# A change to a kernel

A Trainium2 kernel in Tile. Each change is traced through the code before it is run; then its result is given, and at the end why.

## The inputs

From the reference program:

~~~python
D_MODEL = 1024
BATCH = 1
SEQ = 512
DEPTH = 2
N_GROUPS = 4
GROUP_WIDTH = D_MODEL // N_GROUPS
D_MIX = N_GROUPS * GROUP_WIDTH
HEAD_DIM = 64
CHUNK = 64
EPS = 1e-6
MASK_VALUE = -1e30
MIN_POS = 1e-30
HA = GROUP_WIDTH // HEAD_DIM
DK_A = HEAD_DIM
DV_A = HEAD_DIM
HB = GROUP_WIDTH // HEAD_DIM
DK_B = HEAD_DIM // 2
DV_B = HEAD_DIM
GLA_GATE_RANK = 16
GLA_GATE_NORMALIZER = 16.0
HC = GROUP_WIDTH // HEAD_DIM
MLA_Q_RANK = 256
MLA_KV_RANK = 128
MLA_NOPE = 64
MLA_ROPE = 32
MLA_V = HEAD_DIM
ROPE_THETA = 10000.0
Q_BLOCK = 128
HD = GROUP_WIDTH // HEAD_DIM
DK_D = HEAD_DIM
DV_D = HEAD_DIM
GDN_CONV = 4
D_FF = 2816
FFN_CONV = 3
IN_SPLITS = (
    HA * DK_A, HA * DK_A, HA * DV_A, HA * DV_A,
    HB * DK_B, HB * DK_B, HB * DV_B, GLA_GATE_RANK, HB * DV_B,
    MLA_Q_RANK, MLA_KV_RANK, MLA_ROPE,
    HD * DK_D, HD * DK_D, HD * DV_D, HD, HD, HD * DV_D,
)
D_IN = sum(IN_SPLITS)
N_A_LAYERS = DEPTH // 2
N_B_LAYERS = DEPTH - N_A_LAYERS
MAIN_W = (3 * D_MODEL) // 4
def setup_inputs(seed=0):
    out = dict(first_inputs(seed))
    for name, value in second_inputs(seed + 1).items():
        if name != "x":
            out[name + "_2"] = value
    return out
def setup_inputs(seed=0):
    import zlib
    import numpy as np
    out = dict(_drawn_inputs(seed))
    spreads = {}
    factors = {'mla_q_norm_g': 2.733,
     'mem_2': 2.969,
     'a_norm_2': 8.0,
     'a_q_norm_2': 8.0,
     'a_k_norm_2': 8.0,
     'a_lambda_q1_2': 8.0,
     'a_lambda_k1_2': 6.183,
     'a_lambda_k2_2': 5.481,
     'a_subln_2': 8.0,
     'kv_norm_2': 8.0,
     'b_norm_2': 8.0,
     'mem_norm_2': 8.0,
     'mem_w_kv_2': 2.918,
     'mem_q_norm_2': 8.0,
     'mem_k_norm_2': 8.0}
    for name, (base, spread) in spreads.items():
        noise = np.random.default_rng([zlib.crc32(name.encode()), seed]).standard_normal(out[name].shape)
        drawn = base * np.exp(spread * noise) if base else spread * noise
        out[name] = jnp.asarray(drawn.astype(out[name].dtype))
    for name, factor in factors.items():
        out[name] = (out[name] * factor).astype(out[name].dtype)
    return out
~~~

## The kernel

This version passes the check below. Parts that the changes do not touch are left out, as marked.

~~~python
# ... lines 1 to 4 stand in the diff
import concourse.tile as tile
from concourse import mybir
F32 = mybir.dt.float32
F32R = mybir.dt.float32r
U32 = mybir.dt.uint32
I32 = mybir.dt.int32
AF = mybir.ActivationFunctionType
ALU = mybir.AluOpType
AX = mybir.AxisListType
PSUM = bass.MemoryType.PSUM
S = 512
D = 1024
NT = S // 128
KT = D // 128
DFF = 2816
NF = DFF // 128
DIN = 3256
EPS = 1e-6
MASKV = -1e30
OFF = dict(aq=0, af=256, ai=512, ag=768, bq=1024, bk=1152, bv=1280, bc=1536, bg=1552,
           cq=1808, ckv=2064, ckr=2192, dq=2224, dk=2480, dv=2736, db=2992, da=2996, dz=3000)
LEVELS = (32, 16, 8, 4, 2, 1)
def shape_constants():
    p = np.arange(128)
    c = {}
    same = (p[:, None] // 64) == (p[None, :] // 64)
    c["ident"] = np.eye(128)
    c["gt"] = same & (p[:, None] > p[None, :])
    c["le"] = same & (p[:, None] <= p[None, :])
    r = p % 64
# ... lines 35 to 38 left out
    for m in LEVELS:
        lv.append(((r[:, None] // (2 * m)) == (i64[None, :] // (2 * m)))
                  & ((r[:, None] // m) % 2 == 0) & ((i64[None, :] // m) % 2 == 1))
    lv.append(r[:, None] == i64[None, :])
# ... lines 43 to 49 left out
    inv = (np.float32(10000.0) ** (-np.arange(0, 32, 2, dtype=np.float32) / np.float32(32))).astype(np.float32)
    ang = (np.arange(S, dtype=np.float32)[:, None] * inv[None, :]).astype(np.float64)
# ... lines 52 to 54 left out
    rope[96:112] = -np.sin(ang).T
    rope[112:128] = np.sin(ang).T
    c["rope"] = rope
    inv2 = (np.float32(500000.0) ** (-np.arange(0, 16, 2, dtype=np.float32) / np.float32(16))).astype(np.float32)
# ... lines 59 to 63 left out
    for k, v in c.items():
        off[k] = (o, v.shape[1])
        o += v.shape[1]
    arr = np.concatenate([np.asarray(v, np.float32) for v in c.values()], axis=1)
# ... lines 68 to 72 left out
def _offsets(items):
    off, o = {}, 0
    for k, n in items:
# ... lines 76 to 80 left out
def pack(I):
# ... lines 82 to 88 left out
    prow = np.concatenate([rows[k].reshape(-1, 128) for k, _ in _ROWS])
# ... lines 90 to 92 left out
    pbc = np.concatenate([bcs[k].reshape(-1) for k, _ in _BCS])
# ... lines 94 to 100 left out
def turn_parts(e):
    from decimal import Decimal, getcontext
# ... lines 103 to 112 left out
_P2 = _fixed(2 * math.pi - _P1, 2.0 ** -22)
PI2_PARTS = (_P1, _P2, 2 * math.pi - _P1 - _P2)
# ... lines 115 to 117 left out
def run(gen):
    for _ in gen:
        pass
def _aps(args, kw):
    return [a for a in list(args) + list(kw.values()) if hasattr(a, "tensor") and hasattr(a, "shape")]
def _free(ap):
    n = 1
    for v in ap.shape[1:]:
        n *= v
    return n
class Clocks:
    HOP = 0.15
    def __init__(self):
        self.T = {e: 0.0 for e in ("PE", "ACT", "DVE", "POOL", "DMA")}
        self.wrote, self.read, self.slots = {}, {}, {}
    def alloc(self, t, tag, bufs):
        name = t.tensor.name
        live = self.slots.setdefault(tag, [])
        at = 0.0
        if len(live) >= bufs:
            last = lambda n: max(self.wrote.get(n, (0, 0))[0], self.read.get(n, (0, 0))[0])
            old = min(live, key=last)
            live.remove(old)
            at = last(old) + self.HOP
        live.append(name)
        self.wrote[name] = (at, None)
    def cost(self, e, kind, outs, ins):
        n = max(_free(a) for a in outs + ins)
        if e == "PE":
            if kind == "transpose":
                return 0.105
            n = _free(ins[-1])
            return max(0.055, n / 2400) if ins[-1].dtype == F32R else max(0.085, n / 600)
        if e == "ACT":
            return 0.2 + 0.83e-3 * n
        if e == "DVE":
            return 0.15 + (0.52e-3 if kind in ("tensor_scalar", "tensor_copy", "memset") else 1.04e-3) * n
        if e == "POOL":
            return 0.2 + 2.2e-3 * n
        return 2.5
    def note(self, e, kind, args, kw):
        aps = _aps(args, kw)
        outs = [kw[k] for k in ("out", "accum_out") if kw.get(k) is not None] or [args[0]]
        ids = [id(o) for o in outs]
        ins = [a for a in aps if id(a) not in ids]
        if kw.get("op") == ALU.pow:
            d = 0.2 + 0.17 * _free(outs[0])
        else:
            d = self.cost(e, kind, outs, ins)
        at = 0.0 if e == "DMA" else self.T[e]
        after = lambda x: x[0] + (self.HOP if x[1] != e else 0.0)
        for a in ins + outs:
            if a.tensor.name in self.wrote:
                at = max(at, after(self.wrote[a.tensor.name]))
        for a in outs:
            if a.tensor.name in self.read and self.read[a.tensor.name][1] != e:
                at = max(at, after(self.read[a.tensor.name]))
        end = at + d
        if e != "DMA":
            self.T[e] = end
        for a in outs:
            self.wrote[a.tensor.name] = (end, e)
        for a in ins:
# ... lines 181 to 188 stand in the diff
    size = ps
    p0, e0 = divmod(ap.offset, ps)
    offs = [e0]
    run_ = 1
    rest = [(s, n) for s, n in dims[1:] if s and n > 1]
    rest.sort()
    if rest and rest[0][0] == 1:
        run_ = rest[0][1]
        rest = rest[1:]
        while rest and rest[0][0] == run_:
            run_ *= rest[0][1]
            rest = rest[1:]
    for s, n in rest:
        offs = [o + i * s for o in offs for i in range(n)]
    bits = (1 << run_) - 1
    m = 0
    for o in offs:
        m |= bits << o
    out = 0
    for g in range(p0 // 16, (p0 + pn + 15) // 16):
        out |= m << (g * size)
    return out
class Plan:
    def __init__(self, nc):
        self.nc = nc
        self.ops, self.acc, self.tags, self.tile_ops, self.masks = [], {}, {}, {}, {}
    def tile(self, t, tag, bufs):
        self.tags[t.tensor.name] = (tag, bufs)
        self.tile_ops[t.tensor.name] = []
    def mask(self, ap):
        key = (ap.tensor.name, ap.offset, tuple(ap.ap))
        if key not in self.masks:
            self.masks[key] = _mask(ap) if ap.tensor.name in self.tags else 1
        return self.masks[key]
    def add(self, eng, kind, fn, args, kw):
        op = Op()
        op.n, op.eng, op.kind, op.fn, op.args, op.kw = len(self.ops), eng, kind, fn, args, kw
        aps = _aps(args, kw)
        op.outs = [kw[k] for k in ("out", "accum_out") if kw.get(k) is not None]
        if "out" not in kw:
            op.outs.append(args[0])
        ids = [id(o) for o in op.outs]
        op.ins = [a for a in aps if id(a) not in ids]
        op.func = (kw.get("func") or args[2]) if kind == "activation" else None
        preds, op.tiles, op.new = {}, [], []
        for wr, lst in ((False, op.ins), (True, op.outs)):
            for a in lst:
                nm = a.tensor.name
                if nm in self.tile_ops:
                    if not self.tile_ops[nm]:
                        op.new.append(nm)
                    if nm not in op.tiles:
                        op.tiles.append(nm)
                        self.tile_ops[nm].append(op.n)
                if nm in self.skip:
                    continue
                m = self.mask(a)
# ... lines 246 to 263 stand in the diff
    def __getattr__(self, kind):
        f = getattr(self._e, kind)
        def call(*args, **kw):
            n = "DMA" if kind == "dma_start" else self._n
            self._p.add(n, kind, f, args, kw)
            self._c.note(n, kind, args, kw)
        return call
class Net:
    def __init__(self, ctx, tc, I, out, dbg=None, upto=None):
        self.tc, self.nc, self.I, self.out, self.dbg = tc, tc.nc, I, out, dbg
        self.upto = upto
        nc = tc.nc
        self.clk = Clocks()
        self.plan = Plan(nc)
        self.plan.skip = {a.tensor.name for a in I.values()} | {out.tensor.name}
        eng = lambda name, e: Engine(self.clk, self.plan, name, e)
        self.V, self.A, self.G = eng("DVE", nc.vector), eng("ACT", nc.scalar), eng("POOL", nc.gpsimd)
        self.PE, self.SP = eng("PE", nc.tensor), eng("DMA", nc.sync)
        self.n = 0
        pool = lambda name, bufs, **k: ctx.enter_context(tc.tile_pool(name=name, bufs=bufs, **k))
        self.pc = pool("pc", 1)
        self.bufs = {"h": 8, "p": 8, "w": 16}
        self.pools = {k: pool("p4" + k, n) for k, n in self.bufs.items()}
        self.p2_ = pool("p2", 10)
        self.pst = pool("pst", 31)
        self.pst4 = pool("pst4", 10)
        self.pwr = pool("pwr", 2)
        self.pwh = pool("pwh", 4)
        self.pwl = pool("pwl", 4)
        self.pps = {"A": pool("psA", 3, space=PSUM), "S": pool("psS", 3, space=PSUM), "D": pool("psD", 2, space=PSUM)}
# ... lines 294 to 297 left out
    def nm(self, s):
        self.n += 1
        return f"{s}{self.n}"
    def new(self, pool, bufs, shape, dt, tag, name):
        t = pool.tile(list(shape), dt, tag=tag, name=self.nm(name))
        self.clk.alloc(t, tag, bufs)
        self.plan.tile(t, tag, bufs)
        return t
    def when(self, *tiles):
        return max(self.clk.wrote[t.tensor.name][0] for t in tiles)
    def merge(self, *gens):
        live = [[0.0, g] for g in gens]
        while live:
            now = self.clk.T["PE"] + 0.3
# ... lines 312 to 314 left out
            free = [c for c in live if not callable(c[0])]
            ready = [c for c in free if c[0] <= now]
            c = ready[0] if ready else min(free, key=lambda c: c[0])
            try:
                at = next(c[1])
            except StopIteration:
                live.remove(c)
                continue
            if isinstance(at, list):
                i = live.index(c)
                live[i:i] = [[0.0, g] for g in at]
                at = 0.0
            c[0] = at
    def cst(self, shape, dt=F32, name="c"):
        n = self.nm(name)
        t = self.pc.tile(shape, dt, tag=n, name=n)
        self.plan.tile(t, n, 1)
        return t
    def p4(self, shape=(128, 1024), dt=F32, tag="w"):
        return self.new(self.pools[tag], self.bufs[tag], shape, dt, "p4" + tag, f"p4{tag}_")
    def p2(self, shape=(128, 512), dt=F32):
        return self.new(self.p2_, 10, shape, dt, "p2", "p2_")
    def st(self, shape, dt=F32):
        n = 1
        for v in shape[1:]:
            n *= v
        if n <= 16:
            return self.new(self.pst, 31, shape, dt, "st", "st_")
        return self.new(self.pst4, 10, shape, dt, "st4", "st4_")
    def ps(self, tag, shape=(128, 512)):
        return self.new(self.pps[tag], {"A": 3, "S": 3, "D": 2}[tag], shape, F32, "ps" + tag, f"ps{tag}_")
    def dump(self, name, ap):
        if self.dbg is not None and name in self.dbg:
            self.SP.dma_start(out=self.dbg[name], in_=ap)
    def mm(self, out, lhsT, rhs, start=True, stop=True):
        self.PE.matmul(out, lhsT, rhs, start=start, stop=stop)
    def tr(self, out, in_):
        k = in_.shape[0]
        p0 = in_.base_partition()
        self.PE.transpose(out, in_, self.ident[p0:p0 + k, p0:p0 + k])
    def tt(self, out, a, b, op, eng=None):
        (eng or self.V).tensor_tensor(out=out, in0=a, in1=b, op=op)
    def mul(self, out, a, b, eng=None):
        self.tt(out, a, b, ALU.mult, eng)
    def add(self, out, a, b, eng=None):
        self.tt(out, a, b, ALU.add, eng)
    def sub(self, out, a, b, eng=None):
        self.tt(out, a, b, ALU.subtract, eng)
    def ts(self, out, a, s1, op0, s2=None, op1=None, eng=None):
        kw = dict(out=out, in0=a, scalar1=s1, scalar2=s2, op0=op0)
        if op1 is not None:
            kw["op1"] = op1
        (eng or self.V).tensor_scalar(**kw)
# ... lines 368 to 373 left out
    def rstd(self, ss, n, plus=EPS):
        w = ss.shape[1]
# ... lines 376 to 378 left out
        self.G.tensor_tensor(out=r, in0=ms, in1=self.mhalf[:, 0:1].broadcast_to([128, w]), op=ALU.pow)
        return r
    def split(self, hi, lo, src, scale=None, eng=None):
        if scale is None:
            self.act(hi, src, AF.Copy)
            self.sub(lo, src, hi.bitcast(F32), eng)
# ... lines 385 to 391 left out
    def wkey(self, view):
        return view.tensor.name, view.offset, tuple(view.shape)
    def wload(self, view):
        if self.wkey(view) in self.ready_w:
            return self.ready_w.pop(self.wkey(view))
        sh = list(view.shape)
        raw = self.new(self.pwr, 2, sh, F32, "wr", "wr")
# ... lines 399 to 401 left out
        hi = self.new(self.pwh, 4, sh, F32R, "wh", "wh")
        lo = self.new(self.pwl, 4, sh, F32R, "wl", "wl")
# ... lines 404 to 414 left out
    def norm_tok(self, src, gb, dst, r=None):
        if r is None:
            ss = self.st([128, 1])
            self.act(dst, src, AF.Square, accum_out=ss)
# ... lines 419 to 421 left out
    def htiles(self, tag):
        return [[self.p4([128, 2, S], F32R, tag) for _ in range(KT // 2)] for _ in range(2)]
# ... lines 424 to 432 left out
    def next_norm(self, steps, grow, tag, tmp="w"):
# ... lines 434 to 436 left out
        for t, _ in enumerate(steps):
            xn = self.p4(tag=tmp)
            self.xr.append(self.norm_tok(self.xt[t], gb, xn))
            xns.append(xn)
# ... lines 441 to 449 left out
        ps = self.ps("A")
# ... lines 451 to 453 left out
    def fm_first(self, h, ws, rest):
        pss = [self.ps("A") for _ in ws]
# ... lines 456 to 463 left out
    def project(self, items):
        for i, (_, make) in enumerate(items):
            views = next((v for v, _ in items[i + 1:] if v), [])
# ... lines 467 to 476 left out
    def i_tm(self, h, Wv, N, evac, nt=NT, get=None, last=None):
        get = get or self.hp
        kk = 1 << ((1024 // N).bit_length() - 1)
        views = [Wv[:, k0:k0 + kk] for k0 in range(0, KT, kk)]
        def gen():
            ws = [[a.rearrange("p k s c -> p k (s c)") if len(a.shape) == 4 else a for a in self.wload(v)]
                  for v in views]
            for t in range(nt):
# ... lines 485 to 487 left out
                for k in range(KT):
                    w = ws[k // kk]
                    self.mm3(ps, get(h, k, t * 128, (t + 1) * 128), (w[0][:, k % kk, :], w[1][:, k % kk, :]),
# ... lines 491 to 493 left out
            if last:
                last()
        return views, gen
    def i_do(self, fn):
        def gen():
            r = fn()
            if hasattr(r, "__next__"):
                yield from r
            elif r is not None:
# ... lines 503 to 508 left out
    def setup(self):
        nc, I = self.nc, self.I
        cw = CONST_ARR.shape[1]
        cs = self.cst([128, cw], name="consts")
        self.K = {k: cs[:, o:o + w] for k, (o, w) in CONST_OFF.items()}
# ... lines 514 to 516 left out
        self.xt = [self.p4(tag="p") for _ in range(NT)]
# ... lines 518 to 523 left out
    def setup1(self):
        I, cs = self.I, self.cs
# ... lines 526 to 529 left out
        ps = self.ps("S")
# ... lines 531 to 534 left out
        self.col = lambda key, i: col(ROW_OFF[key] + i)
# ... lines 536 to 568 left out
        self.act(e, e, AF.Exp)
        s = self.st([128, 2])
        self.add(s, e[:, 0:2], e[:, 2:4])
        self.V.reciprocal(s, s)
# ... lines 573 to 590 left out
    def finish(self, o, gate, kt0, pst):
# ... lines 592 to 595 left out
        yield lambda: gate.get("done")
# ... lines 597 to 603 left out
    def cumulate(self, b):
        keep = self.p2()
        self.ts(keep.rearrange("p (c j) -> p c j", j=64), self.K["rst"].unsqueeze(1).broadcast_to([128, 8, 64]),
                1.0, ALU.mult, eng=self.G)
        for s in range(0, b.shape[1], S):
            self.V.tensor_tensor_scan(b[:, s:s + S], keep, b[:, s:s + S], 0.0, ALU.mult, ALU.add)
    def gate_done(self, T, f, g):
# ... lines 611 to 613 left out
        T["done"] = True
    def gla_core(self, q, k, b, v, dk, scale, out):
        W = q.shape[1]
# ... lines 617 to 628 left out
        def decays(m):
# ... lines 630 to 634 left out
            self.act(E, E, AF.Exp)
# ... lines 636 to 642 left out
        self.act(kd, kd, AF.Exp)
# ... lines 644 to 647 left out
        self.act(el, b3[:, :, 63], AF.Exp)
# ... lines 649 to 657 left out
        ps = self.ps("S")
# ... lines 659 to 667 left out
        for par in range(2):
# ... lines 669 to 674 left out
            us.append(ps)
# ... lines 676 to 684 left out
        for li in range(len(LEVELS)):
# ... lines 686 to 695 left out
            else:
                E = big()
                self.act(E, b, AF.Exp)
# ... lines 699 to 718 left out
        out.append(o)
    def hgrn_items(self, l, W, h, T):
# ... lines 721 to 724 left out
        def forget(j):
            def evac(ps):
                s = slice(j * S, (j + 1) * S)
                self.act(T["f"][:, s], ps, AF.Sigmoid)
                self.act(T["k"][:, s], ps, AF.Sigmoid, scale=-1.0)
            return evac
        def decay():
# ... lines 732 to 741 left out
            self.act(f, f, AF.Ln)
            self.act(f2, f2, AF.Ln, scale=2.0 ** 60)
# ... lines 744 to 746 left out
        into = lambda key: lambda t, ps: self.act(T[key][:, c(t)], ps, AF.Copy)
        return [self.i_do(start)] + \
            [self.i_fm(h, self.cols(W, OFF["af"] + j * 128, 128), forget(j)) for j in range(2)] + \
            [self.i_do(decay)] + \
            [self.i_fm(h, self.cols(W, OFF["aq"] + j * 128, 128),
                       lambda ps, j=j: self.act(T["q"][:, j * S:(j + 1) * S], ps, AF.Silu)) for j in range(2)] + \
            [self.i_tm(h, self.cols(W, OFF["ai"], 256), 256, into("v")),
             self.i_do(lambda: [self.hgrn_core(l, T)]),
             self.i_tm(h, self.cols(W, OFF["ag"], 256), 256, into("g"),
                       last=lambda: self.gate_done(T, AF.Sigmoid, self.hg[l]))]
# ... lines 757 to 761 left out
    def gla_items(self, l, W, h, T):
        def start():
            T["qk"], T["v"], T["gate"] = (self.p4(tag="p") for _ in range(3))
# ... lines 765 to 771 left out
            self.act(z, z, AF.Exp, scale=-1.0)
            self.act(z, z, AF.Ln, bias=1.0)
# ... lines 774 to 777 left out
        into = lambda key: lambda t, ps: self.act(T[key][:, c(t)], ps, AF.Copy)
        return [self.i_do(start)] + \
            [self.i_fm(h, self.cols(W, OFF["b" + key], 128), lambda ps, key=key: self.act(T[key], ps, AF.Copy))
             for key in "qk"] + \
            [self.i_tm(h, self.cols(W, OFF["bv"], 256), 256, into("v")),
             self.i_do(lambda: [self.gla_mix(l, T)]),
             self.i_tm(h, self.cols(W, OFF["bg"], 256), 256, into("gate"),
                       last=lambda: self.gate_done(T, AF.Silu, self.gg[l]))]
# ... lines 786 to 790 left out
    def small_w(self, l):
        raw = self.new(self.pwr, 2, [128, KT, 56], F32, "wr", "wr")
        self.SP.dma_start(out=raw, in_=self.I["wsm"][l].rearrange("(k p) n -> p k n", p=128))
        hi = self.new(self.pwh, 4, [128, KT, 128], F32R, "wh", "wh")
        lo = self.new(self.pwl, 4, [128, KT, 128], F32R, "wl", "wl")
# ... lines 796 to 809 left out
    def mm3s(self, ps, q, k, more=False):
# ... lines 811 to 813 left out
    def softmax(self, qT, kT, nk, scale, causal, s_out):
        ps = self.ps("S")
# ... lines 816 to 823 left out
        self.act(e[:, :nk], ps[:, :nk], AF.Exp, bias=nmx[:, 0:1], scale=scale, accum_out=s_out)
# ... lines 825 to 827 left out
        ps = self.ps("D")
# ... lines 829 to 838 left out
    def pipe(self, units, depth=2):
        held = []
        for first, second in units:
            held.append((second, first()))
            if len(held) > depth:
                sec, x = held.pop(0)
                sec(x)
            yield self.when(held[0][1]) if len(held) == depth else 0.0
        while held:
            sec, x = held.pop(0)
# ... lines 849 to 851 left out
    def mla_items(self, l, W, h, T):
        def start():
            T["cn"] = [self.p4([128, 2, 384]) for _ in range(2)]
        def low_rank(c0, n):
            def evac(t, ps):
                d = T["cn"][t // 2][:, t % 2, c0:c0 + n]
                ss = self.st([128, 1])
                self.act(d, ps, AF.Square, accum_out=ss)
# ... lines 860 to 863 left out
    def mla_proj(self, l, T):
        I = self.I
        cn2 = T["cn"]
        cn = [cn2[t // 2][:, t % 2, :] for t in range(NT)]
        cT = [self.p4([128, 2, S], F32R) for _ in range(3)]
        raw = self.new(self.pwr, 2, [128, 2, 4, 96], F32, "wr", "wr")
        self.SP.dma_start(out=raw, in_=I["mla_w_uq"][l].rearrange("(k p) (h c) -> p k h c", p=128, h=4))
        hi = self.new(self.pwh, 4, [128, 2, 4, 128], F32R, "wh", "wh")
        lo = self.new(self.pwl, 4, [128, 2, 4, 128], F32R, "wl", "wl")
# ... lines 873 to 876 left out
        raw = self.new(self.pwr, 2, [128, 4, 2, 64], F32, "wr", "wr")
        self.SP.dma_start(out=raw, in_=I["mla_w_ukv"][l].rearrange("p (h two d) -> p h two d", h=4, two=2))
        khi = self.new(self.pwh, 4, [128, 2, 4, 64], F32R, "wh", "wh")
        klo = self.new(self.pwl, 4, [128, 2, 4, 64], F32R, "wl", "wl")
# ... lines 881 to 892 left out
        qT = [self.p4([128, 2, S], F32R, "h") for _ in range(4)]
        kT = [self.p4([128, 2, S], F32R, "h") for _ in range(4)]
# ... lines 895 to 923 left out
    def mla_core(self, l, T):
# ... lines 925 to 927 left out
        for t in range(NT):
            nk = (t + 1) * 128
            box = {}
            for hd in range(4):
                def first(t=t, hd=hd, nk=nk, box=box):
# ... lines 933 to 955 left out
    def gdn_items(self, l, W, h, rest, T):
        outs = []
# ... lines 958 to 967 left out
        def first():
# ... lines 969 to 976 left out
        return [self.i_do(first)] + \
            [self.i_fm(h, views[c], lambda ps, c=c: conv(c, ps)) for c in range(2, 6)] + \
            [self.i_do(lambda: [self.gdn(l, outs, T)]),
             self.i_tm(h, self.cols(W, OFF["dz"], 256), 256,
                       lambda t, ps: self.act(T["gate"][:, c256(t)], ps, AF.Copy),
                       last=lambda: self.gate_done(T, AF.Silu, self.dg[l]))]
# ... lines 983 to 996 left out
    def gdn(self, l, qkv, T0):
# ... lines 998 to 1001 left out
        ps = self.ps("D")
# ... lines 1003 to 1014 left out
        self.act(z, z, AF.Exp, scale=-1.0)
        self.act(z, z, AF.Ln, bias=1.0)
# ... lines 1017 to 1023 left out
        ps = self.ps("D")
# ... lines 1025 to 1080 left out
        dn = self.pdr.tile([128, 1024], F32, tag="dn", name=self.nm("dn"))
# ... lines 1082 to 1092 left out
        for half in range(2):
# ... lines 1094 to 1096 left out
            self.act(lmT[:, s], ps, AF.Exp)
# ... lines 1098 to 1118 left out
        db = [self.pdr.tile([128, 256], F32, tag=f"db{i}", name=self.nm("db")) for i in range(2)]
# ... lines 1120 to 1160 left out
        for c in range(8):
# ... lines 1162 to 1168 left out
            if c == 7:
                break
# ... lines 1171 to 1183 left out
        self.ts(rq8, rq, 64 ** -0.5, ALU.mult, eng=self.G)
# ... lines 1185 to 1193 left out
    def load_x(self, gate, tag):
        xs = []
        for t in range(NT):
# ... lines 1197 to 1199 left out
            xs.append(x)
        return xs
    def store_x(self, t):
        d = self.pdr.tile([128, D], F32, tag=f"xd{t}", name=self.nm("xd"))
        self.SP.dma_start(out=d, in_=self.xt[t])
        self.xd[t] = d
    def residual_norm(self, t, ps2, gb, tag):
# ... lines 1207 to 1209 left out
        self.act(half(junk, 0), ps2[0], AF.Square, accum_out=ss[:, 0:1])
        m0 = self.st([128, 1])
        self.ts(m0, ss[:, 0:1], 1.0 / D, ALU.mult, EPS, ALU.add, self.G)
        self.act(half(junk, 1), ps2[1], AF.Square, accum_out=ss[:, 1:2])
# ... lines 1214 to 1220 left out
    def out_proj(self, W, lhs, order, done, first, second, then):
        nk = 2 * len(order)
        views = [self.out_rows(W, k0, c) for c in (0, 512) for k0 in order] + [None]
        def part(ps, t, n, w):
            for j in range(2):
                self.mm3(ps[t], lhs(order[n] + j, t), (w[0][:, j, :], w[1][:, j, :]), n + j == 0, 2 * n + j == nk - 1)
        late = max(0, len(order) - 4)
        ps0 = [self.ps(p) for p in first]
        ps1 = [None] * NT
        hold = []
        for i, v in enumerate(views[:-1]):
            w = self.wload(v)
            n = i % len(order)
            if i >= len(order) and n >= late:
                hold.append((n, w))
                continue
            if views[i + 1] is not None:
                self.preload(views[i + 1])
            if i == len(order):
                ps1 = [self.ps(p) for p in second]
            for t in range(NT):
                part(ps0 if i < len(order) else ps1, t, n, w)
        for t in range(NT):
# ... lines 1244 to 1249 left out
            done(t, [ps0[t], ps1[t]])
            yield t
    def ffn_views(self, l):
        I = self.I
        return [self.cols(I[k][l], f * 128, 128) for f in range(NF) for k in ("ffn_w_gate", "ffn_w_up")]
    def ffn(self, l, h, rest, then):
        I = self.I
# ... lines 1257 to 1259 left out
        first = self.fm_first(h, [self.wload(v) for v in views[:3]], rest)
        self.preload(views[3])
        def proj(i):
            if i < 3:
                return first[i]
# ... lines 1265 to 1267 left out
        for f in range(NF):
# ... lines 1269 to 1274 left out
            self.act(c, c, AF.Gelu_apprx_tanh)
# ... lines 1276 to 1278 left out
            acts.append(a)
        gb = self.bcast_row(I["post_ffn_g"][l], D)
        self.xt = self.load_x(acts[NF - 1][:, 0, :].bitcast(F32), "w")
        return self.out_proj(Wd, lambda k, t: (acts[k][:, 0, t * 128:(t + 1) * 128], acts[k][:, 1, t * 128:(t + 1) * 128]),
                             list(range(0, NF, 2)), lambda t, ps: self.residual_norm(t, ps, gb, "w"),
                             "SSSD", "AAAD", then)
    def layer1(self, l, steps):
        I = self.I
# ... lines 1287 to 1293 left out
        order = [0, 2, 4, 6]
# ... lines 1295 to 1299 left out
        steps = self.out_proj(Wo, lambda k, t: (mt[k][:, 0, t * 128:(t + 1) * 128], mt[k][:, 1, t * 128:(t + 1) * 128]),
                              order, lambda t, ps: self.residual_norm(t, ps, gb, "p"), "AAAD", "SSSD",
# ... lines 1302 to 1307 left out
    def setup2(self):
        nc, I = self.nc, self.I
        self.linit = 0.8 - 0.6 * math.exp(-0.3 * 0)
# ... lines 1311 to 1318 left out
        self.act(e, e, AF.Exp)
# ... lines 1320 to 1337 left out
        def axpy(src, c, acc):
            o = n32()
            self.stt(o, src, c, acc, ALU.mult, ALU.add)
# ... lines 1341 to 1346 left out
        for hv, e2 in ((h1, 22), (h0, 12)):
# ... lines 1348 to 1351 left out
            if fr is None:
# ... lines 1353 to 1361 left out
        n = rnd(L, 1.0 / (2 * math.pi))
        for part in PI2_PARTS:
            L = axpy(n, -part, L)
        ang = axpy(fr, 2 * math.pi, L)
        n = rnd(ang, 1.0 / (2 * math.pi))
# ... lines 1367 to 1370 left out
        self.act(sin2, ang, AF.Sin)
        self.act(ang, ang, AF.Abs)
        self.ts(ang, ang, -1.0, ALU.mult, math.pi / 2, ALU.add)
        self.act(cos2, ang, AF.Sin)
        self.rot = self.cst([128, 2, NT, 2, 16])
        g4 = self.g16.rearrange("p (w b d) -> p w b d", w=2, b=2)
        for i, tab in enumerate((cos2, sin2)):
# ... lines 1378 to 1380 left out
    def mem_h(self, l, h):
        I = self.I
        gb = self.bcast_row(I["mem_norm_2"][l], D)
        h.extend([self.p4([128, 4, 256], F32R) for _ in range(2)] for _ in range(2))
# ... lines 1385 to 1396 left out
    def mem_items(self, l, out):
# ... lines 1398 to 1420 left out
        get = lambda h, k, c0, c1: tuple(h[i][k // 4][:, k % 4, c0:c1] for i in range(2))
        return [self.i_do(start), self.i_tm(h, self.cols(Wm, 0, 256), 256, keys, 2, get),
                self.i_tm(h, self.cols(Wm, 256, 256), 256,
                          lambda t, ps: self.act(T["v"][:, t * 256:(t + 1) * 256], ps, AF.Copy), 2, get),
# ... lines 1425 to 1433 left out
    def mem_qT(self, l, qn):
        qT = [self.p4([128, 2, S], F32R) for _ in range(2)]
# ... lines 1436 to 1441 left out
    def mem_units(self, qT, kv, done):
        units = []
        for t in range(NT):
            box = {}
            for hd in range(4):
                rr = slice((hd % 2) * 64, (hd % 2) * 64 + 64)
                def first(t=t, hd=hd, rr=rr, box=box):
# ... lines 1449 to 1453 left out
                def second(e, t=t, hd=hd, box=box):
# ... lines 1455 to 1458 left out
                    if hd == 3:
                        r = self.st([128, 4])
                        self.V.reciprocal(r, box["s"])
                        done(t, box["po"], r)
                units.append((first, second))
# ... lines 1464 to 1466 left out
    def layer_a(self, steps):
        I = self.I
# ... lines 1469 to 1472 left out
        def values(g):
            def evac(t, ps):
                if t % 2 == 0 and g % 2 == 0:
                    vt[g // 2, t // 2] = self.p4([128, 2, 512], tag="p")
                self.act(vt[g // 2, t // 2][:, t % 2, (g % 2) * 256:(g % 2) * 256 + 256], ps, AF.Copy)
            return self.i_tm(h, self.cols(W, 1536 + g * 256, 256), 256, evac)
        def qk_items(p, out, tag):
            q2 = []
            def evac(part):
                def f(t, ps):
                    if part == 0 and t % 2 == 0:
                        q2.append(self.p4([128, 2, 8, 64]))
# ... lines 1485 to 1506 left out
        def turn(q2, out, tag):
            yield self.when(*q2)
            qkT = [[self.p4([128, 2, S], F32R, tag) for _ in range(2)] for _ in range(2)]
# ... lines 1510 to 1517 left out
        on = []
        def attn(p, qkT):
            units = []
            on.append(self.p4([128, NT, 2, 128]))
            for t in range(NT):
                nk = (t + 1) * 128
                box = {}
                for i in range(2):
                    hd, rr = 2 * p + i, slice(i * 64, i * 64 + 64)
                    def first(t=t, nk=nk, rr=rr):
# ... lines 1528 to 1531 left out
                        self.V.reciprocal(s, s)
# ... lines 1533 to 1552 left out
                    units.append((first, second))
# ... lines 1554 to 1565 left out
        def gates(g):
            def evac(t, ps):
                if t == 0:
                    gate.append(self.p4([128, NT, 256]))
                self.act(gate[g][:, t, :], ps, AF.Copy)
            def last():
                self.act(gate[g], gate[g], AF.Silu)
# ... lines 1573 to 1575 left out
            return self.i_tm(h, self.cols(W, 2560 + g * 256, 256), 256, evac, last=last)
# ... lines 1577 to 1582 left out
        qk = [[] for _ in range(3)]
        fin = set()
        def core():
            for p in (0, 1, 3, 2):
# ... lines 1587 to 1589 left out
                else:
                    yield lambda: len(qmT) and len(kv)
                    om.append(self.p4([128, NT, 256]))
                    yield from self.pipe(self.mem_units(qmT, kv, mem_out))
                fin.add(p)
        def outs():
# ... lines 1596 to 1598 left out
        v3 = values(0)
# ... lines 1600 to 1602 left out
        items = [(v3[0], lambda: vg), values(1)] + qk_items(0, qk[0], "p") + qk_items(1, qk[1], "w") + \
            [values(2), values(3)] + self.mem_items(0, kv) + [self.i_do(mem_query)] + qk_items(2, qk[2], "w") + \
            [gates(g) for g in range(4)] + [self.i_do(outs)]
        self.merge(core(), self.project(items))
# ... lines 1607 to 1610 left out
        ps = self.ps("S")
# ... lines 1612 to 1616 left out
    def residual(self, t, ps2, last=False):
# ... lines 1618 to 1620 left out
        if last:
# ... lines 1622 to 1626 left out
    def layer_b(self, steps):
        I = self.I
# ... lines 1629 to 1634 left out
        v = [self.p4([128, 2, 512]) for _ in range(2)]
        v2 = self.p4([128, NT, 256])
        kv, qmT, gm, ym = [], [], [], []
        def keys(n):
            def evac(ps):
                kT.append(self.p4([128, 2, S], F32R))
                self.split(kT[n][:, 0, :], kT[n][:, 1, :], ps)
            return self.i_fm(h, self.cols(Wkv, n * 128, 128), evac)
        def values(g):
            dst = lambda t: v[t // 2][:, t % 2, g * 256:(g + 1) * 256] if g < 2 else v2[:, t, :]
            return self.i_tm(h, self.cols(Wkv, 768 + g * 256, 256), 256, lambda t, ps: self.act(dst(t), ps, AF.Copy))
# ... lines 1646 to 1651 left out
        def qg_items(pr):
            T = []
            def query(ps):
                T.append(self.p4([128, 2, S], F32R))
                self.split(T[0][:, 0, :], T[0][:, 1, :], ps, scale=64 ** -0.5)
            def gate(ps):
                T.append(self.p2())
                self.act(T[1], ps, AF.Silu)
# ... lines 1660 to 1663 left out
        def head_units(pr, box):
            units = []
            q, gt = qg[pr]
            for n in (2 * pr, 2 * pr + 1):
                rr = slice((n % 2) * 64, (n % 2) * 64 + 64)
                hb = {"l": {}}
                for kb in (3, 2, 1, 0):
                    N = S - kb * 128
                    def first(kb=kb, N=N, rr=rr, hb=hb):
# ... lines 1673 to 1687 left out
                        self.act(l[:, :N], l[:, :N], AF.Exp, scale=-1.0)
                        self.act(l[:, :N], l[:, :N], AF.Ln, bias=1.0)
# ... lines 1690 to 1692 left out
                        self.ts(hi, l[:, :N], 1.0, ALU.mult, eng=self.G)
                        self.sub(lo, l[:, :N], hi.bitcast(F32))
                        return lo
                    def second(_, kb=kb, N=N, rr=rr, hb=hb, n=n):
# ... lines 1697 to 1699 left out
                        for a, (w, c0, j) in enumerate(mms):
# ... lines 1701 to 1703 left out
                        self.act(lb, lb, AF.Exp)
# ... lines 1705 to 1717 left out
                    units.append((first, second))
            return units
        def mem_query():
            qn = []
            def evac(t, ps):
                if t == 0:
                    qn.append(self.p4())
# ... lines 1725 to 1729 left out
        def mem_gate():
            def evac(t, ps):
                if t == 0:
                    gm.append(self.p4([128, NT, 256]))
                self.act(gm[0][:, t, :], ps, AF.Copy)
            return self.i_tm(h2, self.cols(W, 1024 + 768, 256), 256, evac, last=lambda: self.act(gm[0], gm[0], AF.Silu))
# ... lines 1736 to 1739 left out
        def memory():
            yield lambda: len(qmT) and len(kv) and len(gm)
            ym.append(self.p4([128, NT, 256]))
# ... lines 1743 to 1745 left out
                y[6 + j] = self.emit_y(ym[0][:, :, j * 128:(j + 1) * 128], "w")
        started = []
        def core():
            for pr in (0, 1, 2, 3, 4, 6, 5):
                if pr == 6:
                    yield from memory()
                    continue
                yield lambda: pr in qg
                started.append(pr)
                yield from self.pipe(head_units(pr, {}))
        v0 = values(0)
        vg = v0[1]()
        next(vg), next(vg)
        rest()
        items = [(v0[0], lambda: vg), values(1)] + [keys(n) for n in range(3)] + [self.i_do(second_norm)] + \
            self.mem_items(1, kv) + [keys(n) for n in range(3, 6)] + [values(2)]
        for pr in range(6):
            items += qg_items(pr) + (mem_query() if pr == 1 else [mem_gate()] if pr == 2 else [])
        self.merge(core(), self.project(items))
        self.xt = self.load_x(ym[0][:, 0, :], "w")
        run(self.out_proj(I["b_w_out_2"][0], lambda k, t: tuple(y[k][:, i, t * 128:(t + 1) * 128] for i in range(2)),
                          [0, 2, 6, 4], lambda t, ps: self.residual(t, ps, last=True), "AAAD", "SSSD", []))
    def run(self):
        self.setup()
        steps = iter(range(NT))
        for l in range(2):
            steps = self.layer1(l, steps)
            if steps is None:
                return
# ... lines 1775 to 1781 stand in the diff
_INS = ["x", "w_in", "w_out", "pre_mix_g", "post_mix_g", "pre_ffn_g", "post_ffn_g", "gla_w_gk2", "mla_w_uq",
        "mla_w_ukv", "ffn_w_gate", "ffn_w_up", "ffn_w_down", "mem_2", "positions_2", "a_norm_2", "a_w_in_2",
        "a_w_out_2", "kv_norm_2", "w_kv_shared_2", "b_norm_2", "b_w_in_2", "b_w_out_2", "mem_norm_2", "mem_w_kv_2"]
def device_arrays(inputs):
    d = {k: np.ascontiguousarray(inputs[k]) for k in _INS}
    d.update(pack(inputs))
    return d
def kernel(**inputs):
    import concourse.bacc as _bacc
    from concourse.bass_utils import run_bass_kernel_spmd as _run
    nc = _bacc.Bacc("TRN2", target_bir_lowering=False, num_devices=1)
    arrays, aps = {}, {}
    for name, a in device_arrays(inputs).items():
        arrays[f"in_{name}_dram"] = a
        aps[name] = nc.dram_tensor(f"in_{name}_dram", a.shape, mybir.dt.from_np(a.dtype), kind="ExternalInput").ap()
    out = nc.dram_tensor("out_0_dram", (1, S, D), F32, kind="ExternalOutput").ap()
    with tile.TileContext(nc) as tc:
        body(tc, aps, out)
    r = _run(nc, [arrays], core_ids=[0])
    return r.results[0]["out_0_dram"]
~~~

## The check

Each version is built for the chip and then run in the instruction-level simulator with its race detector on. The run must end, and the outputs must be finite and agree with the reference within bounds. A version can fail by a data race, a semaphore race, a deadlock, NaN or inf, wrong values, a read of memory that it has not written, or a refusal by the build. The simulator fills memory that was never written with NaN and refuses most reads of bytes that still belong to an earlier tile. Tile gives a tile its slot at its first write; tiles of one tag take their slots in the order in which the code first writes them, while other ready work may be reordered; a deadlock over slots is found when the kernel is built.

## Change 1, to the kernel above

~~~diff
--- before.py
+++ after.py
@@ -1,4 +1,5 @@
 from contextlib import ExitStack
+import heapq
 import math
 import numpy as np
 import concourse.bass as bass
@@ -181,8 +182,8 @@
             if a.tensor.name in self.wrote:
                 self.read[a.tensor.name] = max(self.read.get(a.tensor.name, (0.0, e)), (end, e))
 class Op:
-    __slots__ = ("n", "eng", "kind", "fn", "args", "kw", "outs", "ins", "cost", "func", "preds", "succs", "tiles",
-                 "new", "start", "end")
+    __slots__ = ("n", "eng", "kind", "fn", "args", "kw", "outs", "ins", "cost", "func", "preds", "succs", "soft", "tiles",
+                 "new", "start", "end", "table")
 def _mask(ap):
     dims = list(ap.ap)
     ps, pn = dims[0]
@@ -246,18 +247,239 @@
                 acc = self.acc.setdefault(nm, [])
                 for i, am, aw in acc:
                     if (wr or aw) and i != op.n and am & m:
-                        preds[i] = preds.get(i, False) or aw
+                        preds[i] = None
                 if wr:
                     acc[:] = [x for x in acc if x[1] & ~m or x[0] == op.n]
                 acc.append((op.n, m, wr))
+        op.succs, op.soft = [], []
+        for i in preds:
+            self.ops[i].succs.append(op.n)
+        for nm in op.tiles:
+            i = self.tile_ops[nm][0]
+            if i != op.n and i not in preds:
+                preds[i] = None
+                self.ops[i].soft.append(op.n)
         op.preds = list(preds)
-        op.succs = []
-        for i in op.preds:
-            self.ops[i].succs.append(op.n)
         self.ops.append(op)
     def emit(self):
-        for op in self.ops:
-            op.start = op.fn(*op.args, **op.kw)
+        for op in self.order():
+            if op.table == "natural_log_exp_and_others":
+                self.nc.scalar.preload_act_table_set(op.table)
+            op.fn(*op.args, **op.kw)
+    def cost(self, op):
+        n = max([_free(a) for a in op.outs] + [_free(a) for a in op.ins])
+        psum = any(a.tensor.name.startswith("ps") for a in op.ins)
+        if op.eng == "PE":
+            if op.kind == "transpose":
+                return 0.11
+            n = _free(op.ins[-1])
+            return max(0.055, n / 2370) if op.ins[-1].dtype == F32R else max(0.12, n / 600)
+        if op.eng == "ACT":
+            acc = 0.1 if op.kw.get("accum_out") is not None else 0.0
+            return (0.05 if psum else 0.09) + 0.833e-3 * n + acc
+        if op.eng == "DVE":
+            if op.kind == "reciprocal":
+                return 0.07 + 6.25e-3 * n
+            if op.kind == "memset":
+                return 0.01 + 1.042e-3 * n
+            fast = op.kind in ("tensor_scalar", "tensor_copy") and not psum
+            ptr = any(hasattr(op.kw.get(k), "tensor") for k in ("scalar", "scalar1", "scalar2"))
+            return 0.07 + (0.521e-3 if fast else 1.042e-3) * n + (0.06 if ptr else 0.0)
+        if op.eng == "POOL":
+            if op.kw.get("op") == ALU.pow:
+                return 0.3 + 0.165 * _free(op.outs[0])
+            return 0.15 + (2.1e-3 if op.kind == "tensor_tensor" else 3.33e-3) * n
+        return 0.45
+    HOP = {("ACT", "DVE"): 0.13, ("ACT", "PE"): 0.16, ("ACT", "POOL"): 0.06, ("DVE", "ACT"): 0.13, ("DVE", "PE"): 0.2,
+           ("DVE", "POOL"): 0.155, ("PE", "ACT"): 0.2, ("PE", "DVE"): 0.2, ("POOL", "DVE"): 0.06, ("POOL", "PE"): 0.15,
+           ("POOL", "ACT"): 0.06, ("ACT", "ACT"): 0.15, ("DVE", "DVE"): 0.13, ("POOL", "POOL"): 0.09, ("PE", "PE"): 0.0}
+    TABLES = {AF.Exp: "natural_log_exp_and_others", AF.Ln: "natural_log_exp_and_others", AF.Silu: "silu",
+              AF.Sigmoid: "sigmoid", AF.Gelu_apprx_tanh: "gelu", AF.Sin: "sin"}
+    TABLE_LOAD = 1.3
+    PATIENCE = 4.0
+    def feasible(self):
+        ops = self.ops
+        used = dict.fromkeys((tag for tag, _ in self.tags.values()), 0)
+        left = {nm: len(u) for nm, u in self.tile_ops.items()}
+        indeg = [len(op.preds) for op in ops]
+        heap = [op.n for op in ops if not op.preds]
+        blocked, rank, k = {}, [0] * len(ops), 0
+        while heap:
+            op = ops[heapq.heappop(heap)]
+            full = [self.tags[nm][0] for nm in op.new if used[self.tags[nm][0]] >= self.tags[nm][1]]
+            if full:
+                blocked.setdefault(full[0], []).append(op.n)
+                continue
+            rank[op.n] = k
+            k += 1
+            for nm in op.new:
+                used[self.tags[nm][0]] += 1
+            for nm in op.tiles:
+                left[nm] -= 1
+                if not left[nm]:
+                    tag = self.tags[nm][0]
+                    used[tag] -= 1
+                    for n in blocked.pop(tag, ()):
+                        heapq.heappush(heap, n)
+            for s in op.succs + op.soft:
+                indeg[s] -= 1
+                if not indeg[s]:
+                    heapq.heappush(heap, s)
+        assert k == len(ops), "tiles do not suffice"
+        return rank
+    def order(self):
+        ops = self.ops
+        hop = lambda a, b: self.HOP.get((a, b), 0.1)
+        for op in ops:
+            op.cost = self.cost(op)
+            op.table = None
+        tail = [0.0] * len(ops)
+        for op in reversed(ops):
+            lat = op.cost if op.eng != "DMA" else 4.0
+            tail[op.n] = lat + max((hop(op.eng, ops[s].eng) + tail[s] for s in op.succs), default=0.0)
+        prio = self.priority(tail)
+        rank = self.feasible()
+        seq, load, free, first, done = {}, {}, {}, {}, {}
+        left, tend, span = {}, {}, {}
+        for nm, uses in self.tile_ops.items():
+            left[nm], tend[nm] = len(uses), 0.0
+            if uses:
+                span[nm] = (rank[uses[0]], max(rank[n] for n in uses))
+                seq.setdefault(self.tags[nm][0], []).append(nm)
+        pos, bufs = {}, dict(self.tags.values())
+        for tag, names in seq.items():
+            names.sort(key=lambda nm: span[nm][0])
+            free[tag] = [0.0] * bufs[tag]
+            done[tag] = [False] * len(names)
+            ends, load[tag], first[tag] = [], [], 0
+            for k, nm in enumerate(names):
+                pos[nm] = k
+                ends = [e for e in ends if e >= span[nm][0]] + [span[nm][1]]
+                assert len(ends) <= bufs[tag], (tag, nm)
+                load[tag].append(len(ends))
+        def can(nm):
+            tag = self.tags[nm][0]
+            ld, dn = load[tag], done[tag]
+            if tag in ("wr", "wh", "wl"):
+                return first[tag] == pos[nm]
+            return all(ld[m] < bufs[tag] for m in range(first[tag], pos[nm]) if not dn[m])
+        def take(nm):
+            tag = self.tags[nm][0]
+            heapq.heappop(free[tag])
+            ld, dn, k = load[tag], done[tag], pos[nm]
+            dn[k] = True
+            for m in range(first[tag], k):
+                if not dn[m]:
+                    ld[m] += 1
+            while first[tag] < len(dn) and dn[first[tag]]:
+                first[tag] += 1
+        def drop(nm, t):
+            tag = self.tags[nm][0]
+            heapq.heappush(free[tag], t)
+            ld, dn, k = load[tag], done[tag], pos[nm]
+            last = span[nm][1]
+            for m in range(first[tag], len(dn)):
+                if span[seq[tag][m]][0] > last:
+                    break
+                if not dn[m]:
+                    ld[m] -= 1
+        engines = ("PE", "ACT", "DVE", "POOL", "DMA")
+        clock = dict.fromkeys(engines, 0.0)
+        ready = {e: [] for e in engines}
+        later = {e: [] for e in engines}
+        blocked = {}
+        indeg = [len(op.preds) for op in ops]
+        at = [0.0] * len(ops)
+        table, bw = None, 0.0
+        events = []
+        for op in ops:
+            if not indeg[op.n]:
+                heapq.heappush(later[op.eng], (0.0, op.n))
+        for e in engines:
+            heapq.heappush(events, (0.0, e))
+        out = []
+        while len(out) < len(ops):
+            t, e = heapq.heappop(events)
+            if clock[e] > t:
+                continue
+            while later[e] and later[e][0][0] <= t:
+                _, n = heapq.heappop(later[e])
+                heapq.heappush(ready[e], (prio[n], n))
+            pick, skipped = None, []
+            while ready[e]:
+                p, n = heapq.heappop(ready[e])
+                op = ops[n]
+                wait, tag = None, None
+                for nm in op.new:
+                    tag = self.tags[nm][0]
+                    if not free[tag] or not can(nm):
+                        wait = math.inf
+                        break
+                    if free[tag][0] > t:
+                        wait = free[tag][0]
+                        break
+                if wait is not None:
+                    if wait < math.inf:
+                        heapq.heappush(later[e], (wait, n))
+                    else:
+                        blocked.setdefault(tag, []).append(n)
+                    continue
+                if e == "ACT" and op.func in self.TABLES and self.TABLES[op.func] != table and at[n] + self.PATIENCE > t:
+                    skipped.append((p, n))
+                    continue
+                pick = n
+                break
+            if pick is None and skipped:
+                pick = skipped.pop(0)[1]
+            for x in skipped:
+                heapq.heappush(ready[e], x)
+            if pick is None:
+                if later[e]:
+                    heapq.heappush(events, (max(later[e][0][0], t + 1e-6), e))
+                continue
+            op = ops[pick]
+            start = t
+            wake = set()
+            for nm in op.new:
+                take(nm)
+                wake.add(self.tags[nm][0])
+            if e == "ACT" and op.func in self.TABLES and self.TABLES[op.func] != table:
+                table = op.table = self.TABLES[op.func]
+                start += self.TABLE_LOAD
+            op.start = start
+            clock[e] = end = start + op.cost
+            if e == "DMA":
+                n = 4e-6 * math.prod(op.outs[0].shape)
+                bw = end = max(bw, start + 1.8) + n / 0.36
+                end += 0.9
+            op.end = end
+            out.append(op)
+            for nm in op.tiles:
+                left[nm] -= 1
+                tend[nm] = max(tend[nm], end)
+                if not left[nm]:
+                    drop(nm, tend[nm] + 0.15)
+                    wake.add(self.tags[nm][0])
+            for tag in wake:
+                for n in blocked.pop(tag, ()):
+                    f = ops[n].eng
+                    heapq.heappush(later[f], (t, n))
+                    heapq.heappush(events, (max(t, clock[f]), f))
+            for s in op.succs + op.soft:
+                f = ops[s].eng
+                if s in op.succs:
+                    at[s] = max(at[s], end + hop(e, f))
+                else:
+                    at[s] = max(at[s], start + 0.01)
+                indeg[s] -= 1
+                if not indeg[s]:
+                    heapq.heappush(later[f], (at[s], s))
+                    heapq.heappush(events, (max(at[s], clock[f]), f))
+            heapq.heappush(events, (clock[e], e))
+        self.total = max(op.end for op in ops)
+        return sorted(out, key=lambda op: (op.start, op.n))
+    def priority(self, tail):
+        return list(range(len(tail)))
 class Engine:
     def __init__(self, clocks, plan, name, eng):
         self._c, self._p, self._n, self._e = clocks, plan, name, eng
@@ -1775,7 +1997,8 @@
             if l == 0:
                 self.setup2()
         self.layer_b(self.layer_a(steps))
-        self.plan.emit()
+        with self.tc.manual_schedule():
+            self.plan.emit()
 def body(tc, I, out, dbg=None, upto=None):
     with ExitStack() as ctx:
         Net(ctx, tc, I, out, dbg, upto).run()
~~~

### Trace

1. Hunks in order.
 - `import heapq` is added.
 - `Op` gains the slots `soft` and `table`.
 - `Plan.add` records all predecessors plus "soft" edges from the first toucher of a tile to its later touchers.
 - `emit` walks `self.order()` instead of program order, and may call `preload_act_table_set` first.
 - New `cost`, `feasible`, `order` and `priority`; `feasible` and `order` touch pool tags such as `wr`, `wh`, `wl`, `p4h/p4p/p4w`, `p2`, `st`, `st4`, `psA`, `psS`, `psD`.
 - `run` wraps `emit` in `tc.manual_schedule()`.
 No shape, operand or buffer count changes.

2. Names. `heapq` and `math` are imported. Each `Op` attribute that is set (`cost`, `table`, `soft`, `start`, `end`) is in `__slots__`. `self.cost(op)` is a Plan method and `op.cost` a slot, so they do not clash. `self.nc` is set in `Plan.__init__`. `cost` takes `max([_free(a) for a in op.outs] + ...)`, never empty because `outs` holds at least one AP. `op.ins[-1]` is read only for a matmul, which has `lhsT` and `rhs`.

3. Do the recorded edges cover every true dependence? They now matter, since emission leaves program order. `if (wr or aw) and i != op.n and am & m` covers RAW, WAR and WAW. A write drops earlier accesses only if `x[1] & ~m` is zero, that is, fully covered; those were already made predecessors of this write, so order holds transitively. In `self.act(e, e, AF.Exp)` the same object is out and in, so `ins` loses it, but the write conflicts with all earlier accesses. `_mask` rounds partitions to groups of 16, which only adds edges.

4. DRAM tiles. `dn`, `db0/1` and `xd{t}` come from `self.pdr.tile`, not `self.new`, so they are absent from `tags`; `mask` gives 1, so all accesses to one such tensor conflict. Two tiles of the same DRAM tag have no edge between them. Can the second `xd0` be written before the first is read? `store_x` stores `self.xt[t]`, and `load_x` replaces `self.xt`, with the residual built on it; the printed parts indicate a data chain. Layer 1's `dn` comes from layer 0's result. The intermediate lines are left out; the visible chain orders them.

5. Is the sorted result topological? `sorted(out, key=lambda op: (op.start, op.n))`. A true successor gets `at[s] = max(at[s], end + hop(e, f))`; every cost is positive, so even the PE-to-PE hop of 0.0 gives a later start. A soft successor gets `start + 0.01`. With a table load, `start += self.TABLE_LOAD` happens before both uses. So neither kind of edge is reversed, and each queue receives its producers first.

6. Slots, by hand for `psD`, 2 buffers. `free = [0.0, 0.0]`. First tile: `take` pops one; second pops the other; the third sees `not free[tag]` and goes to `blocked`. When the first tile's `left` reaches 0, `drop(nm, tend + 0.15)` pushes that time and wakes the third, whose start is at least `tend + 0.15`, later than the start of every access to the first. At any point in the sorted list at most two tiles are live. The ACT delay only moves a first write later, within its reserved interval. One op with two new tiles of one tag would check the same `free` for both before `take` pops either; the printed pairing `dst`/`accum_out=ss` uses different tags (`p4w` or another `p4` tag, and `st`).

7. Can the search itself stall? `feasible` runs the lowest ready index, and `rank` is a complete order or the assert fires. `can` requires `ld[m] < bufs[tag]` for every earlier unstarted tile, and `take` then raises `ld[m]`; it never exceeds `bufs`. `drop` lowers it for unstarted `m` with `span` start at or before `last`, exactly those counted. Hence the remaining ops stay runnable in rank order. For `wr/wh/wl`, `first[tag] == pos[nm]` forces that order directly. Middle trip: a tile with span [5, 10] does not count against one starting at 12, and in rank order it has ended by then. The last trip leaves `len(out) == len(ops)`. Whether `feasible` meets its assert depends on left-out parts; the unchanged buffer counts already serve program order.

8. Lost wakeups? Blocked ops are filed under the tag that failed, and `take` and `drop` both put that tag in `wake`. An event skipped by `clock[e] > t` has a later one, pushed as `(clock[e], e)`. With ACT ops all skipped for patience, `pick = skipped.pop(0)[1]` still advances.

9. PSUM bits. Groups in disjoint columns of one bank have disjoint masks, so nothing in Plan keeps them apart. The Trainium skill's PSUM page says a second first-matmul in the same bank and quadrant clears the first group's bits, after which its next matmul overwrites. Could `box["po"]`, shared by four heads, interleave? `priority` is program order, and a following matmul of a group is available at exactly `clock["PE"]` (hop 0.0), so a group runs contiguously once its operands are ready. Interleaving needs a late operand inside a group while a later group in that bank is ready. `out_proj` gives each `t` its own tile. The lines building the shared banks are left out. This stays open as a possible, not shown, fault.

10. ACT tables. The preload is issued only when `op.table` is the exp/ln set, and the skill's ScalarE page lists both functions in it. Other functions keep the automatic load.

11. Races. Semaphores remain the framework's, derived from emission order; the manual schedule fixes order rather than adding waits. Cross-engine bank accesses are tracked from the same order.

12. Weighing: no certain fault found. The riskiest new access is a matmul pulled between two matmuls of another group in a shared bank; what closes it in the ordinary case is `return list(range(len(tail)))` together with `("PE", "PE"): 0.0`. The forecast is a pass, with wrong values as the main alternative.

Verdict before the run: it passes the check (chance of passing: 66 in 100).

### Result

The version passed the check.

## Why change 1 passed

A near version deadlocked:

~~~text
DeadlockException: Deadlock detected!
Tile wr2068_2163 (needed by I-3599, InstDMACopy from kernel.py::263) is waiting for a slot of tag 'wr' of pool 'pwr' (bufs=2); all of that tag's slots are held by wr53_148, wr56_151.
Tile psS_65_160 (needed by I-3649, InstMatmult from kernel.py::263) is waiting for a slot of tag 'psS' of pool 'psS' (bufs=3); all of that tag's slots are held by psS_34_129, psS_35_130, psS_38_133.
If the tiles on a line above must be live at the same time, raise bufs= for their tag or give some of them another tag.
  line 2013, in kernel: with tile.TileContext(nc) as tc:
~~~

From that version to this one:

~~~diff
--- before.py
+++ after.py
@@ -183,5 +183,5 @@
                 self.read[a.tensor.name] = max(self.read.get(a.tensor.name, (0.0, e)), (end, e))
 class Op:
-    __slots__ = ("n", "eng", "kind", "fn", "args", "kw", "outs", "ins", "cost", "func", "preds", "succs", "tiles",
+    __slots__ = ("n", "eng", "kind", "fn", "args", "kw", "outs", "ins", "cost", "func", "preds", "succs", "soft", "tiles",
                  "new", "start", "end", "table")
 def _mask(ap):
@@ -248,12 +248,17 @@
                 for i, am, aw in acc:
                     if (wr or aw) and i != op.n and am & m:
-                        preds[i] = preds.get(i, False) or aw
+                        preds[i] = None
                 if wr:
                     acc[:] = [x for x in acc if x[1] & ~m or x[0] == op.n]
                 acc.append((op.n, m, wr))
+        op.succs, op.soft = [], []
+        for i in preds:
+            self.ops[i].succs.append(op.n)
+        for nm in op.tiles:
+            i = self.tile_ops[nm][0]
+            if i != op.n and i not in preds:
+                preds[i] = None
+                self.ops[i].soft.append(op.n)
         op.preds = list(preds)
-        op.succs = []
-        for i in op.preds:
-            self.ops[i].succs.append(op.n)
         self.ops.append(op)
     def emit(self):
@@ -317,5 +322,5 @@
                     for n in blocked.pop(tag, ()):
                         heapq.heappush(heap, n)
-            for s in op.succs:
+            for s in op.succs + op.soft:
                 indeg[s] -= 1
                 if not indeg[s]:
@@ -461,7 +466,10 @@
                     heapq.heappush(later[f], (t, n))
                     heapq.heappush(events, (max(t, clock[f]), f))
-            for s in op.succs:
+            for s in op.succs + op.soft:
                 f = ops[s].eng
-                at[s] = max(at[s], end + hop(e, f))
+                if s in op.succs:
+                    at[s] = max(at[s], end + hop(e, f))
+                else:
+                    at[s] = max(at[s], start + 0.01)
                 indeg[s] -= 1
                 if not indeg[s]:
~~~

The scheduler books a tile's slot only when it picks the op whose `op.new` lists that tile, the first toucher in traced order. Tile gives the slot at the first write emitted. The two agree only if that op is emitted before every other toucher.

Data edges alone do not ensure this: two writes to disjoint parts of a tile fail `am & m`, so a later-traced write could be picked before the op holding `new`, without passing `can` or `free`. The tile then occupies a slot the books do not count, and `span`, taken from `rank[uses[0]]`, starts too late.

The line that holds it is `self.ops[i].soft.append(op.n)`, counted in both walks by `for s in op.succs + op.soft` and timed by `at[s] = max(at[s], start + 0.01)`, which keeps the order through the final sort by `start`.

The near version lacks these lines. Its message shows the consequence: `psS_65_160` finds all three `psS` slots held and `wr2068_2163` both `wr` slots. The booking takes `wr` tiles strictly in order, by `first[tag] == pos[nm]`, so a booked `wr2068` would come long after `wr53` and `wr56` had been released. The DMA that the message names as needing `wr2068_2163` therefore looks like such an unbooked write, waiting in the DMA queue ahead of its turn; the lines that write that tile are left out, and how the `psS` wait hangs on it is not shown. The rule comes from the code together with Tile's first-write slot rule.

On a chip. No chip run of this version is shown, and a pass in the simulator leaves that open.

The trace in hindsight. The forecast was right. Steps 5 to 7 carried it: ordered starts, and slots freed before reuse. Step 5 showed soft edges are not reversed, but no step said why they exist, so the main risk was closed only in passing.

Step 9 is false in "so a group runs contiguously once its operands are ready": priority is the trace index, so a lower-numbered matmul that becomes ready mid-group goes first. Step 12 leans on the same claim in "what closes it in the ordinary case".

The result settles step 7's assert (its condition held, so it did not fire) and, for the simulator only, step 9's wrong values. Step 4 (DRAM tiles), the paired new tiles of step 6 and step 9's banks rested on left-out lines; steps 10 and 11 assumed builder behaviour.

To carry over. When a scheduler that reorders ops books a tile's slot at one designated op, check that every other toucher, including writers of disjoint parts, is ordered after that op in both the feasibility walk and the emitted order.
